# Scratch space for the element squares of the final RMS norm on the scalar engine

A Trainium2 kernel in raw Bass, reviewed for correctness before it was run.

## The reference

~~~python
import math
import jax, jax.numpy as jnp
from jax import lax
import numpy as np
D_MODEL = 1024
BATCH = 1
SEQ = 256
DEPTH = 1
DEC_BATCH = 8
DEC_SEQ = 1
PAST_LEN = 2048
PAGE_SIZE = 128
D_CONV = D_MODEL
CONV_W = 3
N_RET_HEADS = 4
RET_DK = D_MODEL // N_RET_HEADS
RET_DV = 2 * RET_DK
RET_QK = N_RET_HEADS * RET_DK
RET_VDIM = N_RET_HEADS * RET_DV
RET_CHUNK = 128
ROPE_BASE = 10000.0
N_EXPERTS = 32
TOP_K = 4
D_FF = D_MODEL
SWIGLU_ALPHA = 1.702
SWIGLU_LIMIT = 7.0
EXPERT_BLOCK = 128
NORM_EPS = 1e-5
SPLIT_WIDTHS = (D_CONV, D_CONV, D_CONV, RET_QK, RET_QK, RET_VDIM, RET_VDIM, D_MODEL, D_MODEL)
N_IN_COLS = sum(SPLIT_WIDTHS)
kernel_name = "hybrid_conv_retention_moe_step"
def rmsnorm(x, g):
    x32 = x.astype(jnp.float32)
    y = x32 * lax.rsqrt(jnp.mean(x32 * x32, axis=-1, keepdims=True) + NORM_EPS)
    return (y * g.astype(jnp.float32)).astype(x.dtype)
def rotary(x, pos):
    half = x.shape[-1] // 2
    inv = ROPE_BASE ** (-jnp.linspace(0.0, 1.0, half, dtype=jnp.float32))
    ang = pos.astype(jnp.float32)[:, None] * inv[None, :]
    cos = jnp.cos(ang)[None, :, None, :]
    sin = jnp.sin(ang)[None, :, None, :]
    x32 = x.astype(jnp.float32)
    x1, x2 = x32[..., :half], x32[..., half:]
    return jnp.concatenate([x1 * cos - x2 * sin, x1 * sin + x2 * cos], axis=-1)
def retention_chunkwise(q, k, v, s0):
    B, L, H, DK = q.shape
    DV = v.shape[-1]
    C = math.gcd(L, RET_CHUNK)
    n = L // C
    log_g = jnp.log1p(-jnp.exp2(-5.0 - jnp.arange(H, dtype=jnp.float32)))
    pos = jnp.arange(C, dtype=jnp.float32)
    diff = pos[:, None] - pos[None, :]
    decay_mask = jnp.where(diff >= 0, jnp.exp(jnp.maximum(diff, 0.0)[None] * log_g[:, None, None]), 0.0)
    q_decay = jnp.exp((pos + 1.0)[None, :] * log_g[:, None])[..., None]
    k_decay = jnp.exp((C - 1.0 - pos)[None, :] * log_g[:, None])[..., None]
    chunk_decay = jnp.exp(C * log_g)[:, None, None]
    def to_chunks(t):
        return t.reshape(B, n, C, H, t.shape[-1]).transpose(1, 0, 3, 2, 4)
    qc, kc, vc = to_chunks(q), to_chunks(k), to_chunks(v.astype(jnp.float32))
    def step(S, inp):
        qb, kb, vb = inp
        scores = jnp.einsum('bhqd,bhkd->bhqk', qb, kb) * decay_mask
        intra = jnp.einsum('bhqk,bhkv->bhqv', scores, vb)
        cross = jnp.einsum('bhqd,bhdv->bhqv', qb * q_decay, S)
        S_new = chunk_decay * S + jnp.einsum('bhkd,bhkv->bhdv', kb * k_decay, vb)
        return S_new, intra + cross
    s_final, out = lax.scan(step, s0.astype(jnp.float32), (qc, kc, vc))
    out = out.transpose(1, 0, 3, 2, 4).reshape(B, L, H, DV)
    return out, s_final.astype(s0.dtype)
def short_conv(u, buf, w):
    L = u.shape[1]
    full = jnp.concatenate([buf.astype(u.dtype), u], axis=1)
    y = w[0] * full[:, 0:L]
    for i in range(1, CONV_W):
        y = y + w[i] * full[:, i:i + L]
    return y, full[:, -(CONV_W - 1):]
def mixer(xn, pos, conv_buf, ret_state, w_in, conv_w, w_a, w_b, w_o):
    B, L, _ = xn.shape
    proj = jnp.einsum('bld,dc->blc', xn, w_in)
    idx = [int(i) for i in np.cumsum(SPLIT_WIDTHS)[:-1]]
    cb, cc, ch, q, k, v, g, ga, gb = jnp.split(proj, idx, axis=-1)
    conv_out, conv_new = short_conv(cc * ch, conv_buf, conv_w)
    o_a = jnp.einsum('blc,cd->bld', cb * conv_out, w_a)
    qh = rotary(q.reshape(B, L, N_RET_HEADS, RET_DK), pos)
    kh = rotary(k.reshape(B, L, N_RET_HEADS, RET_DK), pos) * (RET_DK ** -0.5)
    vh = v.reshape(B, L, N_RET_HEADS, RET_DV)
    r, ret_new = retention_chunkwise(qh, kh, vh, ret_state)
    r = r * lax.rsqrt(jnp.mean(r * r, axis=-1, keepdims=True) + NORM_EPS)
    r = (jax.nn.silu(g.astype(jnp.float32)) * r.reshape(B, L, RET_VDIM)).astype(xn.dtype)
    o_b = jnp.einsum('blv,vd->bld', r, w_b)
    merged = jax.nn.sigmoid(ga) * o_a + jax.nn.sigmoid(gb) * o_b
    return jnp.einsum('bld,de->ble', merged, w_o), conv_new, ret_new
def expert_ffn(xb, w1, b1, w2, b2):
    h = xb @ w1 + b1
    gate, up = h[:, :D_FF], h[:, D_FF:]
    gate = jnp.minimum(gate, SWIGLU_LIMIT)
    up = jnp.clip(up, -SWIGLU_LIMIT, SWIGLU_LIMIT)
    glu = gate * jax.nn.sigmoid(SWIGLU_ALPHA * gate)
    return ((up + 1.0) * glu) @ w2 + b2
def moe_ffn(x, w_router, b_router, w_e1, b_e1, w_e2, b_e2):
    shp = x.shape
    xt = x.reshape(-1, D_MODEL)
    T = xt.shape[0]
    logits = xt.astype(jnp.float32) @ w_router.astype(jnp.float32) + b_router.astype(jnp.float32)
    top_vals, top_idx = lax.top_k(logits, TOP_K)
    gates = jax.nn.softmax(top_vals, axis=-1)
    TK = T * TOP_K
    flat_e = top_idx.reshape(TK)
    order = jnp.argsort(flat_e, stable=True)
    sorted_e = flat_e[order]
    counts = jnp.zeros((N_EXPERTS,), jnp.int32).at[flat_e].add(1)
    padded = (counts + EXPERT_BLOCK - 1) // EXPERT_BLOCK * EXPERT_BLOCK
    pad_end = jnp.cumsum(padded)
    pad_start = pad_end - padded
    start = jnp.cumsum(counts) - counts
    dest = pad_start[sorted_e] + jnp.arange(TK, dtype=jnp.int32) - start[sorted_e]
    n_blocks = -(-TK // EXPERT_BLOCK) + N_EXPERTS
    rows = n_blocks * EXPERT_BLOCK
    token_of = (order // TOP_K).astype(jnp.int32)
    row_token = jnp.zeros((rows,), jnp.int32).at[dest].set(token_of)
    block_expert = jnp.minimum(
        jnp.searchsorted(pad_end, jnp.arange(n_blocks, dtype=jnp.int32) * EXPERT_BLOCK, side='right'),
        N_EXPERTS - 1).astype(jnp.int32)
    xb = xt[row_token].reshape(n_blocks, EXPERT_BLOCK, D_MODEL)
    def run_block(args):
        blk, e = args
        return expert_ffn(blk, w_e1[e], b_e1[e], w_e2[e], b_e2[e])
    yb = lax.map(run_block, (xb, block_expert)).reshape(rows, D_MODEL)
    y_assign = yb[dest] * gates.reshape(TK)[order][:, None].astype(x.dtype)
    y = jnp.zeros((T, D_MODEL), x.dtype).at[token_of].add(y_assign.astype(x.dtype))
    return y.reshape(shp)
def layer(x, pos, conv_buf, ret_state, norm1, w_in, conv_w, w_a, w_b, w_o,
          norm2, w_router, b_router, w_e1, b_e1, w_e2, b_e2):
    m, conv_new, ret_new = mixer(rmsnorm(x, norm1), pos, conv_buf, ret_state, w_in, conv_w, w_a, w_b, w_o)
    h = x + m
    h = h + moe_ffn(rmsnorm(h, norm2), w_router, b_router, w_e1, b_e1, w_e2, b_e2)
    return h, conv_new, ret_new
def setup_inputs(seed: int = 0) -> dict:
    key = jax.random.key(seed)
    ks = jax.random.split(key, 20)
    f32 = jnp.float32
    nrm = lambda k, s, sc: jax.random.normal(k, s, f32) * sc
    return {
        "x_prompt": nrm(ks[0], (BATCH, SEQ, D_MODEL), 1.0),
        "x_sample": nrm(ks[1], (DEC_BATCH, DEC_SEQ, D_MODEL), 1.0),
        "state_conv": nrm(ks[2], (DEPTH, DEC_BATCH, CONV_W - 1, D_CONV), 0.5),
        "state_ret": nrm(ks[3], (DEPTH, DEC_BATCH, N_RET_HEADS, RET_DK, RET_DV), 0.1),
        "norm1": 1.0 + nrm(ks[4], (DEPTH, D_MODEL), 0.02),
        "w_in": nrm(ks[5], (DEPTH, D_MODEL, N_IN_COLS), D_MODEL ** -0.5),
        "conv_w": nrm(ks[6], (DEPTH, CONV_W, D_CONV), CONV_W ** -0.5),
        "w_a": nrm(ks[7], (DEPTH, D_CONV, D_MODEL), D_CONV ** -0.5),
        "w_b": nrm(ks[8], (DEPTH, RET_VDIM, D_MODEL), RET_VDIM ** -0.5),
        "w_o": nrm(ks[9], (DEPTH, D_MODEL, D_MODEL), D_MODEL ** -0.5),
        "norm2": 1.0 + nrm(ks[10], (DEPTH, D_MODEL), 0.02),
        "w_router": nrm(ks[11], (DEPTH, D_MODEL, N_EXPERTS), D_MODEL ** -0.5),
        "b_router": nrm(ks[12], (DEPTH, N_EXPERTS), 0.01),
        "w_e1": nrm(ks[13], (DEPTH, N_EXPERTS, D_MODEL, 2 * D_FF), D_MODEL ** -0.5),
        "b_e1": nrm(ks[14], (DEPTH, N_EXPERTS, 2 * D_FF), 0.02),
        "w_e2": nrm(ks[15], (DEPTH, N_EXPERTS, D_FF, D_MODEL), D_FF ** -0.5),
        "b_e2": nrm(ks[16], (DEPTH, N_EXPERTS, D_MODEL), 0.02),
        "norm_f": 1.0 + nrm(ks[17], (D_MODEL,), 0.02),
    }
def reference(x_prompt, x_sample, state_conv, state_ret, norm1, w_in, conv_w, w_a, w_b, w_o,
              norm2, w_router, b_router, w_e1, b_e1, w_e2, b_e2, norm_f):
    B, L = x_prompt.shape[0], x_prompt.shape[1]
    pos_p = jnp.arange(L, dtype=jnp.int32)
    pos_s = PAST_LEN + jnp.arange(x_sample.shape[1], dtype=jnp.int32)
    h_p, h_s = x_prompt, x_sample
    conv_p_l, ret_p_l, conv_s_l, ret_s_l = [], [], [], []
    for l in range(DEPTH):
        conv0 = jnp.zeros((B, CONV_W - 1, D_CONV), x_prompt.dtype)
        ret0 = jnp.zeros((B, N_RET_HEADS, RET_DK, RET_DV), state_ret.dtype)
        h_p, cp, rp = layer(h_p, pos_p, conv0, ret0, norm1[l], w_in[l], conv_w[l], w_a[l], w_b[l], w_o[l],
                            norm2[l], w_router[l], b_router[l], w_e1[l], b_e1[l], w_e2[l], b_e2[l])
        h_s, cs, rs = layer(h_s, pos_s, state_conv[l], state_ret[l], norm1[l], w_in[l], conv_w[l], w_a[l],
                            w_b[l], w_o[l], norm2[l], w_router[l], b_router[l], w_e1[l], b_e1[l], w_e2[l], b_e2[l])
        conv_p_l.append(cp); ret_p_l.append(rp); conv_s_l.append(cs); ret_s_l.append(rs)
    y_prompt = rmsnorm(h_p, norm_f)
    y_sample = rmsnorm(h_s, norm_f)
    conv_prompt = jnp.stack(conv_p_l)
    ret_prompt = jnp.stack(ret_p_l)
    conv_sample = jnp.stack(conv_s_l)
    ret_sample = jnp.stack(ret_s_l)
    return (y_prompt, y_sample, conv_prompt, ret_prompt, conv_sample, ret_sample)
_drawn_inputs = setup_inputs
def setup_inputs(seed=0):
    import zlib
    import numpy as np
    out = dict(_drawn_inputs(seed))
    spreads = {}
    factors = {'b_router': 2.813, 'b_e1': 5.501, 'b_e2': 6.277, 'norm_f': 2.87}
    for name, (base, spread) in spreads.items():
        noise = np.random.default_rng([zlib.crc32(name.encode()), seed]).standard_normal(out[name].shape)
        drawn = base * np.exp(spread * noise) if base else spread * noise
        out[name] = __import__('jax').numpy.asarray(drawn.astype(out[name].dtype))
    for name, factor in factors.items():
        out[name] = (out[name] * factor).astype(out[name].dtype)
    return out
~~~

## The kernel before

This version passed the check below.

Parts that the change does not touch are left out, as marked.

~~~python
import concourse.bass as bass
from concourse import mybir
from contextlib import ExitStack
import numpy as np
F32 = mybir.dt.float32
BF16 = mybir.dt.bfloat16
I32 = mybir.dt.int32
ALU = mybir.AluOpType
ACT = mybir.ActivationFunctionType
AX = mybir.AxisListType
D = 1024
LP = 256
NS = 8
T = LP + NS
TT = 3
ROWS = (128, 128, NS)
KD = D // 128
H = 4
DK = D // H
DV = 2 * DK
NV = DV // 128
PAST = 2048
E = 32
TOP = 4
SLOTS = 64
PAIRS = E // 2
MAX_ROUNDS = -(-T // SLOTS)
ALPHA = 1.702
LIMIT = 7.0
EPS = 1e-5
PRIMED = 1
ADDS = 5
ADD_BANKS = (3, 6, 7, 4, 2)
TURN_BANKS = (5, 3)
Y_BANKS = (4, 2)
ADD_TILES = ((0, 0), (0, 1), (1, 0), (1, 1))
TILE_ORDER = (2, 0, 1)
SPLITS = ((0, 2, 0, D), (0, 0, 0, D), (1, 2, 0, D), (1, 0, 0, D),
          (0, 1, 0, D // 2), (0, 1, D // 2, D), (1, 1, 0, D // 2), (1, 1, D // 2, D))
RANKED = 4096.0
RING = 12
CH = 2048
MIXER_CHUNKS = 5 * RING
# ... lines 44 to 46 left out
PAIR_CHUNKS = 2 * (W1_CHUNKS + W2_CHUNKS)
WIDE = W1_KS * 2 * D
SLOT_CHUNKS = WIDE // CH
RING_SLOTS = RING // SLOT_CHUNKS
WIDE_SLOTS = RING_SLOTS + 2
FIRST_ORDER = (0, 1, 2, 3, 6, 4, 5, 7, 8, 9, 10, 11)
COUNTED = PAIR_CHUNKS - 4
SPARE_PAIRS = 2
SPARE_PARTS = 5
QUARTERS = 4
QUARTER_BANKS = (2, 0, 1, 2)
C_ID = 0
C_TRI = C_ID + 128
C_KDEC = C_TRI + 128
C_SLOT = C_KDEC + 2 * H
C_THR = C_SLOT + SLOTS
C_PICK = C_THR + MAX_ROUNDS
C_COS = C_PICK + E + 2
C_SIN, C_COSK, C_SINK = C_COS + T, C_COS + 2 * T, C_COS + 3 * T
C_MASK = C_COS + 4 * T
N_CONST = C_MASK + H * LP
TABLE_PARTS = (0, C_COS, C_MASK, N_CONST)
W_CB, W_CC, W_CH, W_Q, W_K, W_V, W_G, W_GA, W_GB = (0, 1024, 2048, 3072, 4096, 5120, 7168, 9216, 10240)
# ... lines 70 to 136 left out
FILLING, ROUND_FILLINGS = round_of_fillings()
LOOP_FILLINGS = 2 * PAIR_CHUNKS // WIDE_SLOTS
# ... lines 139 to 164 left out
PROJ_BANKS = 3
RS_BANK, TURN_BANK, SUM_BANK = 3, 4, 5
DEFERRED = (2, 3)
STEP_EVERY = 6.2
SUMMED = 4
VALUES_TO_STEP = 18.0
CONV_ORDER = (("cc", 0), ("ch", 0), ("cc", 1), ("cb", 0), ("ch", 1))
# ... lines 172 to 266 left out
    use("count", 1)
    for i, h in enumerate(DEFERRED):
        use(("st", h, 0), (0, 3)[i])
        use(("st", h, 1), (4, 2)[i])
    return plan, count
def build(nc, a, o):
    order = mixer_order()
    plan, uses = bank_plan(order)
    ctx = ExitStack()
    with ctx:
        def sb(name, shape, dt=F32):
            return ctx.enter_context(nc.sbuf_tensor(name, shape, dt))
        def sem(name):
            return ctx.enter_context(nc.semaphore(name))
        ring = sb("ring", [128, RING, CH])
        hx = sb("hx", [128, TT, D])
        cst = sb("cst", [128, N_CONST])
        par = sb("par", [128, KD, N_PAR])
        ones = sb("ones", [128, 128])
        stat = sb("stat", [128, 16])
        sums3 = sb("sums3", [128, 2, QUARTERS + 2])
        router = sb("router", [128, KD, E])
        router_b = sb("router_b", [128, E])
        rg = sb("rg", [128, 2, TT, E + 2])
        rgc = sb("rgc", [128, 2, TT, 2])
        rounds_i = sb("rounds_i", [128, 1], I32)
        hs = sb("hs", [128, D // 4])
        arena = sb("arena", [128, 21700])
        def view(at, *dims):
            n = int(np.prod(dims))
            assert at + n <= 21700
            v = arena[:, at:at + n]
            if len(dims) == 2:
                v = v.rearrange("p (a b) -> p a b", a=dims[0])
            if len(dims) == 3:
                v = v.rearrange("p (a b c) -> p a b c", a=dims[0], b=dims[1])
            return v
        xnT = view(0, KD, T)
        xsT = view(2112, KD, 32)
        rT = view(2368, H * NV, T)
        x_raw = view(2368, KD, T)
        x_gained = view(4480, KD, T)
        x_squares = view(10816, KD, T)
        cos_r, sin_r = view(15100, T), view(15364, T)
        sg = view(6592, 2, 4, T)
        qT = view(8704, 4, T)
        kT = view(9760, 4, T)
        rot = view(10816, 4, T)
        v_sb = view(11872, 2, DV)
        values = [v_sb, v_sb, v_sb, view(14000, 2, DV)]
        vs_sb = view(12896, 128)
        ktok = view(13024, 2, DK)
        sc = view(13536, 384)
        st = view(14000, 2, DV)
        sq = view(15100, NV, T)
        rinv = view(16160, T)
        rq = hx[:, 0:2, :].rearrange("p a (b v) -> p (a b) v", b=2)
        one_col = view(21576, 63)
        qv = view(21640, 2, 2 * NS)
        ks = view(17448, 2, 2 * NS)
        S = [view(17480 + 1024 * n, 2, DV) for n in range(3)]
        vb = [view(20552 + 512 * n, DV) for n in range(2)]
        cc = view(8704, 4, T)
        U = view(9760, 4, T + 2)
        cv = view(10824, 4, T)
        aT = view(11880, KD, T)
        ctok = view(14000, D)
        merged = view(6592, KD, T)
        gas = merged
        gbs = view(8704, KD, T)
        xn2 = [view(0, D), cst[:, C_COS:C_COS + D], view(1024, D)]
        hT = view(8704, KD, T)
        ws = view(0, D)
        route = view(14400, 20, E)
        squares2 = [view(10816, D), view(10816 + 3 * D // 2, D), view(18144, D)]
        xp = view(10816, 3 * 2 * D // 2).bitcast(BF16).rearrange("p (t n d) -> p t n d", n=3, t=2)
        spare = [hx[:, 2, :], view(15072, D), cst[:, C_COS + D:C_COS + 2 * D]]
        spare_low, spare_high = view(17120, 512), view(19168, 512)
        v_kept = [view(15072, 2, DV), view(16096, 2, DV)]
        k_kept = [view(17120, 2, DK), view(17632, 2, DK)]
        st_kept = [view(18144, 2, DV), cst[:, C_COS:C_COS + D].rearrange("p (k v) -> p k v", k=2)]
        xps = view(13888, D // 2).bitcast(BF16)
        P = view(2048, TT * 2 * SLOTS // 2).bitcast(BF16).rearrange("p (t s) -> p t s", s=SLOTS)
        Pg = view(14400, TT * 2, SLOTS)
        pick = view(2240, SLOTS).bitcast(BF16).rearrange("p (e s) -> p e s", e=2)
        xgT = view(0, KD, 128)
        gcl = view(1024, 512)
        ucl = view(1536, 512)
        sig = view(17632, 512)
        acts = ucl
        squares3 = view(10816, 5, 256)
        y_gained = view(16096, D // 2)
        actT = view(16096, 2, 512)
        ysb = view(18144, D)
        pgT = view(21344, LP + 32)
        n2b = cst[:, C_COS + D:C_COS + 2 * D]
        b2 = view(17148, D)
        b1 = view(18172, 2 * D)
        bp = view(20320, D).bitcast(BF16)
        P32 = view(10560, 2, SLOTS)
        bp2 = view(19808, D // 2).bitcast(BF16)
        bias_rest = view(10816, 2 * D)
        bias_part = view(12864, D).bitcast(BF16)
        wide_slots = [ring[:, 2 * SLOT_CHUNKS * n:2 * SLOT_CHUNKS * (n + 1), :].rearrange("p a n -> p (a n)")
                      for n in range(RING_SLOTS // 2)] + [view(2368, 2 * WIDE)]
        slots = [wide_slots[n // 2][:, WIDE * (n % 2):WIDE * (n % 2 + 1)] for n in range(WIDE_SLOTS)]
        same_row, nfs, nfb = slots[0][:, 0:128], slots[0][:, 128:384], slots[0][:, 384:384 + D]
        tri_b = sb("tri_b", [128, 128], BF16)
        ones_b = sb("ones_b", [128, 128], BF16)
        sel_b = sb("sel_b", [128, TT, E], BF16)
        rs_t = sb("rs_t", [128, 128])
        sample_part = view(10816 + 3 * D // 2, 3 * D // 2).bitcast(BF16).rearrange("p (n d) -> p n d", n=3)
        psum = [ctx.enter_context(nc.psum_tensor(f"bank{n}", [128, 512], F32)) for n in range(8)]
        cos, sin = cst[:, C_COS:C_COS + T], cst[:, C_SIN:C_SIN + T]
        cosk, sink = cst[:, C_COSK:C_COSK + T], cst[:, C_SINK:C_SINK + T]
        ident = cst[:, C_ID:C_ID + 128]
        tri = cst[:, C_TRI:C_TRI + 128]
        slot_no = cst[:, C_SLOT:C_SLOT + SLOTS]
        def mask(h, n):
            return cst[:, C_MASK + h * LP:C_MASK + h * LP + n]
        v_kept_dram = nc.dram_tensor("v_kept", (len(DEFERRED), 128, 2, DV), F32, kind="Internal").ap()
        k_kept_dram = nc.dram_tensor("k_kept", (len(DEFERRED), 128, 2, DK), F32, kind="Internal").ap()
        v_dram = nc.dram_tensor("v_decode", (H, NS, DV), F32, kind="Internal").ap()
        chunk = [sem(f"chunk{n}") for n in range(RING)]
        slot_in = [chunk[SLOT_CHUNKS * n] for n in range(RING_SLOTS)] + [sem("rT_slot_in"), sem("merged_slot_in")]
        slot_base = [MIXER_CHUNKS // RING] * RING_SLOTS + [0, 0]
        chunk_used = sem("chunk_used")
        piece = [[chunk[SLOT_CHUNKS * ((W2_FS - 1) * c + n) + 1] for n in range(W2_FS - 1)] for c in range(W2_CHUNKS)] \
            + [[sem(f"piece{c}_{n}") for n in range(W2_FS - 1)] for c in range(W2_CHUNKS)]
        piece_base = [MIXER_CHUNKS // RING] * W2_CHUNKS + [0] * W2_CHUNKS
        quarter_done, quarter_combined, quarter_added = sem("quarter_done"), sem("quarter_combined"), sem("quarter_added")
        quarter_lo, quarter_hi, quarter_squared = sem("quarter_lo"), sem("quarter_hi"), sem("quarter_squared")
        filled = [sem(f"filled{n}") for n in range(8)]
        emptied = [sem(f"emptied{n}") for n in range(8)]
        x_in = [sem(f"x_in{t}") for t in range(TT)]
        cst_in = [sem(f"cst_in{n}") for n in range(3)]
        par_in, router_in, router_ready, row0_out = sem("par_in"), sem("router_in"), sem("router_ready"), sem("row0_out")
        const_set = sem("const_set")
        raw_in = [sem(f"raw_in{n}") for n in range(2)]
        first_w = [[sem(f"first_w{j}_{n}") for n in range(2)] for j in range(3)]
        x_squared, x_summed, xg_ready, xn_ready = sem("x_squared"), sem("x_summed"), sem("xg_ready"), sem("xn_ready")
        xsT_ready = sem("xsT_ready")
        dve = sem("dve")
        qk_ready = sem("qk_ready")
        vs_out = [sem("vs_out0"), sem("vs_out1")]
        gate_sig, st_out = sem("gate_sig"), sem("st_out")
        qs_ready = sem("qs_ready")
        S_in = [sem(f"S_in{n}") for n in range(3)]
        S_out = [sem(f"S_out{n}") for n in range(3)]
        vb_in = [sem(f"vb_in{n}") for n in range(2)]
        S_scaled, S_new, S_read = sem("S_scaled"), sem("S_new"), sem("S_read")
        rq_half, rq_ready, rq_used = sem("rq_half"), sem("rq_ready"), sem("rq_used")
        sq_ready, sq_half, sq_sum = sem("sq_ready"), sem("sq_half"), sem("sq_sum")
        rT_ready, ctok_out, merged_ready = sem("rT_ready"), sem("ctok_out"), sem("merged_ready")
        saved, kept_in, kept_read = sem("saved"), sem("kept_in"), sem("kept_read")
        kept_out = sem("kept_out")
        spare_in = sem("spare_in")
        prepared = sem("prepared")
        late_in = sem("late_in")
        sumsq2, mean2, root2 = sem("sumsq2"), sem("mean2"), sem("root2")
        part_ready, rest_ready, parts_zero = sem("part_ready"), sem("rest_ready"), sem("parts_zero")
        h_decode, xps_ready = sem("h_decode"), sem("xps_ready")
        xn2_ready, below_max, gate_exp = sem("xn2_ready"), sem("below_max"), sem("gate_exp")
        selected, routed, rounds_ready = sem("selected"), sem("routed"), sem("rounds_ready")
        first_hot = sem("first_hot")
        cols_ready, pick_ready, pick_read, P_ready = sem("cols_ready"), sem("pick_ready"), sem("pick_read"), sem("P_ready")
        gathered, xg_lo, xg_hi = sem("gathered"), sem("xg_lo"), sem("xg_hi")
        pg_turned, pgT_ready = sem("pg_turned"), sem("pgT_ready")
        up_done, g_clip, u_clip, sig_ready, ug_ready, act_ready = (sem("up_done"), sem("g_clip"), sem("u_clip"),
                                                                   sem("sig_ready"), sem("ug_ready"), sem("act_ready"))
        act_turned, actT_ready, down_done = sem("act_turned"), sem("actT_ready"), sem("down_done")
        y_ready, y_hi_ready = sem("y_ready"), sem("y_hi_ready")
        combined, added, round_done = sem("combined"), sem("added"), sem("round_done")
        hs_zero, hs_ready, tail_in, pad_zero = sem("hs_zero"), sem("hs_ready"), sem("tail_in"), sem("pad_zero")
        hs_squared, hs_summed, hs_root, hs_inv, hs_out = (sem("hs_squared"), sem("hs_summed"), sem("hs_root"), sem("hs_inv"),
                                                          sem("hs_out"))
        mean3, root3, inv3 = sem("mean3"), sem("root3"), sem("inv3")
        gained, y_scaled, y_last, y_out = sem("gained"), sem("y_scaled"), sem("y_last"), sem("y_out")
        block = ctx.enter_context(nc.Block())
        def fill(pe, name):
            bank, n = plan[name]
# ... lines 448 to 461 left out
        def was_filled(eng, name):
            bank, n = plan[name]
            eng.wait_ge(filled[bank], n)
        by_quarter = hx[:, 0:2, :].rearrange("p t (c q n) -> p t c q n", c=2, q=QUARTERS)
        def quarter_is_done(eng, r, it, q):
            if q % 2 == 0:
# ... lines 468 to 478 left out
        def _(sp):
# ... lines 480 to 609 left out
            for j in range(4):
                sp.dma_start(o["y_sample"][:, 0, 256 * j:256 * (j + 1)], hs[32 * j:32 * j + NS, :]).then_inc(y_out, 16)
            sp.wait_ge(y_scaled, 1)
            sp.dma_start(o["y_prompt"][0, 0:128, :], hx[:, 0, :]).then_inc(y_out, 16)
# ... lines 614 to 618 left out
        def _(pool):
            pool.memset(stat[:, :], 1.0).then_inc(const_set, 1)
            pool.memset(ones[:, :], 1.0).then_inc(const_set, 1)
            pool.memset(rg[:, :, :, :], 0.0).then_inc(const_set, 1)
# ... lines 623 to 626 left out
            pool.memset(ones_b[:, :], 1.0).then_inc(const_set, 1)
            pool.memset(hs[:, :], 0.0).then_inc(hs_zero, 1)
            src = a["state_ret"][0]
            total = H * NS
# ... lines 631 to 719 left out
        def _(ac):
            for primed in (xg_lo,):
                ac.sem_inc(primed, PRIMED)
            ac.wait_ge(const_set, 1)
            ac.activation(stat[:, 13:14], stat[:, 12:13], ACT.Sqrt)
            for half in range(2):
                ac.wait_ge(raw_in[half], 16)
                ac.activation(x_squares[:, 4 * half:4 * half + 4, :], x_raw[:, 4 * half:4 * half + 4, :], ACT.Square)\
                    .then_inc(x_squared, 1)
            bank = read(ac, "x_sums")
            empties(ac.activation(rinv[:, :], bank[:, 0:T], ACT.Sqrt, scale=1.0 / D, bias=stat[:, 15:16]), "x_sums")
            for event in order:
                what, *which = event
# ... lines 733 to 799 left out
                elif what == "sqr":
# ... lines 801 to 803 left out
                    if h >= 1:
                        was_filled(ac, ("ss", h - 1))
                    ac.activation(sq[:, :, :], rT[:, NV * h:NV * (h + 1), :], ACT.Square).then_inc(sq_ready, 1)
                elif what == "ss":
                    bank = read(ac, event)
                    if h >= 1:
                        ac.wait_ge(rT_ready, h)
                    empties(ac.activation(rinv[:, :], bank[:, 0:T], ACT.Sqrt, scale=1.0 / DV, bias=stat[:, 15:16]), event)
                elif what == "ct":
                    bank = read(ac, event)
                    if h == 0:
                        was_filled(ac, ("out", H - 1, 1))
                        ac.wait_ge(saved, 32 * len(DEFERRED))
                    empties(ac.activation(ctok[0:NS + 2, 512 * h:512 * (h + 1)], bank[0:NS + 2, :], ACT.Copy), event)
                    if h == 1:
                        for g in range(2):
                            was_read(ac, ("ct", g))
                        ac.dma_start(o["conv_prompt"][0, 0], ctok[0:2, :]).then_inc(ctok_out, 16)
                        ac.dma_start(o["conv_sample"][0, :, 1, :], ctok[2:2 + NS, :]).then_inc(ctok_out, 16)
                elif what == "proj":
                    (name, g), j = which
                    if name == "g":
                        bank = read(ac, event)
                        if j == 0 and g >= 2:
                            ac.wait_ge(rT_ready, g - 1)
                        ac.activation(sg[:, g % 2, j, :], bank[:, 0:T], ACT.Sigmoid).then_inc(gate_sig, 1)
                    elif name == "cc":
                        bank = read(ac, event)
                        if g == 1:
                            was_read(ac, ("proj", ("ch", 0), j))
                        empties(ac.activation(cc[:, j, :], bank[:, 0:T], ACT.Copy), event)
                    elif name in ("ga", "gb"):
                        bank = read(ac, event)
                        if name == "ga" and j == 0:
                            ac.wait_ge(rT_ready, H - 1 + g)
                        if (name, g, j) == ("gb", 0, 0):
                            was_filled(ac, ("proj", ("wa", 1), 3))
                        dst = (gas if name == "ga" else gbs)[:, 4 * g + j, :]
                        empties(ac.activation(dst, bank[:, 0:T], ACT.Sigmoid), event)
            def norm2(t):
                n = ROWS[t]
                ac.activation(squares2[t][0:n, :], hx[0:n, t, :], ACT.Square, accum_out=stat[0:n, t:t + 1]).then_inc(sumsq2, 1)
                ac.wait_ge(mean2, TILE_ORDER.index(t) + 1)
                ac.activation(stat[:, 6 + t:7 + t], stat[:, 3 + t:4 + t], ACT.Sqrt).then_inc(root2, 1)
            def split(part, t, lo=0, hi=D):
                n = ROWS[t]
                if part == 0:
                    ac.wait_ge(xn2_ready, TILE_ORDER.index(t) + 1 + (1 if lo else 0))
                else:
                    ac.wait_ge(rest_ready, SPLITS.index((0, t, lo, hi)) + 1)
                dst = xp[:, t, part, lo:hi] if t < 2 else sample_part[0:n, part, :]
                ac.activation(dst, xn2[t][0:n, lo:hi], ACT.Copy).then_inc(part_ready, 1)
            use = ("wo", 2, 0)
            bank = read(ac, use)
            for j in range(4):
                ins = ac.activation(ws[0:NS, 256 * j:256 * (j + 1)], bank[32 * j:32 * j + NS, 0:256], ACT.Copy)
            empties(ins, use)
            ac.wait_ge(h_decode, 1)
            norm2(2)
            ac.wait_ge(hs_zero, 1)
            for j in range(4):
                ac.activation(hs[32 * j:32 * j + NS, :], hx[0:NS, 2, 256 * j:256 * (j + 1)], ACT.Copy).then_inc(hs_ready, 1)
            for c in range(2):
                was_read(ac, ("wo", 0, c))
            norm2(0)
            ac.wait_ge(parts_zero, 1)
            split(0, 2)
            split(0, 0)
            bank = read(ac, ("hT", 0, 1))
            empties(ac.activation(hT[:, 4:8, 0:128], bank[:, :].rearrange("p (k q) -> p k q", k=4), ACT.Copy), ("hT", 0, 1))
            split(1, 2)
            split(1, 0)
            ac.wait_ge(rest_ready, SPLITS.index((1, 2, 0, D)) + 1)
            ac.wait_ge(part_ready, SPLITS.index((1, 2, 0, D)) + 1)
            for part in range(3):
                ac.activation(xps[32 * part:32 * part + NS, :], sample_part[0:NS, part, :], ACT.Copy).then_inc(xps_ready, 1)
            for c in range(2):
                was_read(ac, ("wo", 1, c))
            ac.wait_ge(xps_ready, 3)
            norm2(1)
            split(0, 1, 0, D // 2)
            split(0, 1, D // 2, D)
            def low_half(g):
                ac.wait_ge(gathered, 2 * g + (1 + PRIMED))
                ac.activation(xgT[:, 0:4, :], psum[6][:, :].rearrange("p (k s) -> p k s", k=4), ACT.Copy).then_inc(xg_lo, 1)
            def state_half(i, g):
                ac.activation(st_kept[i][:, g, :], read(ac, ("st", DEFERRED[i], g))[:, :], ACT.Copy).then_inc(kept_read, 1)
            ac.wait_ge(xn2_ready, 4)
            state_half(0, 0)
            state_half(0, 1)
            low_half(0)
            ac.wait_ge(below_max, 1)
            ac.activation(route[:, 3:6, :], route[:, 3:6, :], ACT.Exp).then_inc(gate_exp, 1)
            split(1, 1, 0, D // 2)
            split(1, 1, D // 2, D)
            ac.wait_ge(rest_ready, len(SPLITS))
            state_half(1, 0)
            state_half(1, 1)
            ac.wait_ge(rounds_ready, 1)
            rounds = ac.value_load(rounds_i[0:1, 0:1], min_val=1, max_val=MAX_ROUNDS)
            ac.wait_ge(kept_out, 16)
            def square(t, q):
                ac.activation(squares3[:, 2 * (q % 2) + t, :].rearrange("p (c n) -> p c n", c=2), by_quarter[:, t, :, q, :],
                              ACT.Square, accum_out=sums3[:, t, q:q + 1]).then_inc(quarter_squared, 1)
            with ac.Fori(0, rounds) as r:
                def expert_pair(pair, last=False):
                    it = r * PAIRS + pair
                    ac.wait_ge(pg_turned, it + (1 + PRIMED))
                    ac.wait_ge(pad_zero, 1)
                    ac.activation(pgT[:, 0:T], psum[TURN_BANKS[0]][:, 0:T], ACT.Copy).then_inc(pgT_ready, 1)
                    for e in range(2):
                        ac.wait_ge(g_clip, 2 * it + e + 1)
                        ac.activation(sig, gcl, ACT.Sigmoid, scale=ALPHA).then_inc(sig_ready, 1)
                        if e == 0:
                            low_half(it + 1)
                        elif last:
                            ac.activation(stat[:, 13:14], stat[:, 12:13], ACT.Sqrt)
                        ac.wait_ge(act_turned, 2 * it + e + 1)
                        ac.activation(actT[:, e, :], psum[TURN_BANKS[e]][:, :], ACT.Copy).then_inc(actT_ready, 1)
                    for e in range(1 if last else 2):
                        ac.wait_ge(down_done, 2 * it + e + 1)
                        ac.activation(ysb[SLOTS * e:SLOTS * (e + 1), 512:1024], psum[Y_BANKS[e]][64:128, :], ACT.Copy)\
                            .then_inc(y_hi_ready, 1)
                    if not last:
                        return
                    for q in range(QUARTERS):
                        quarter_is_done(ac, r, it, q)
                        ac.activation(ysb[64:128, 512 + 128 * q:512 + 128 * (q + 1)], psum[QUARTER_BANKS[q]][64:128, 128 * q:128 * (q + 1)],
                                      ACT.Copy).then_inc(quarter_hi if q < QUARTERS - 1 else y_hi_ready, 1)
                        if q in (1, 2):
                            for t in range(2):
                                ac.wait_ge(quarter_added, 4 * r + 2 * (q - 1) + t + 1)
                                square(t, q - 1)
                with ac.Fori(0, PAIRS - 1) as pair:
                    expert_pair(pair)
                expert_pair(PAIRS - 1, last=True)
            for t in range(2):
                ac.wait_ge(added, ADDS * PAIRS * rounds + t + 1)
                square(t, 2)
            ac.wait_ge(added, ADDS * PAIRS * rounds + 3)
            ac.activation(squares3[:, 4, :], hs[:, :], ACT.Square, accum_out=stat[:, 4:5]).then_inc(hs_squared, 1)
            for t in range(2):
                ac.wait_ge(added, ADDS * PAIRS * rounds + t + 4)
                square(t, 3)
                ac.wait_ge(mean3, 1)
                ac.wait_ge(quarter_squared, 4 * rounds + 2 + t + 1)
                ac.activation(stat[:, 8 + t:9 + t], sums3[:, t, 3:4], ACT.Sqrt, scale=1.0 / D,
                              bias=sums3[:, t, 5:6]).then_inc(root3, 1)
                if t == 0:
                    ac.wait_ge(hs_summed, 1)
                    ac.activation(stat[:, 7:8], psum[3][:, 0:1], ACT.Sqrt, scale=1.0 / D, bias=stat[:, 15:16]).then_inc(hs_root, 1)
            ac.wait_ge(inv3, 2)
            ac.wait_ge(gained, 1)
            ac.activation(y_gained, y_gained, ACT.Copy, scale=stat[:, 11:12]).then_inc(y_last, 1)
            ac.wait_ge(y_last, 1)
            ac.dma_start(o["y_prompt"][0, 128:256, 512:D], y_gained).then_inc(y_out, 16)
            ac.wait_ge(row0_out, 16)
            ac.wait_ge(st_out, 16 * (H - len(DEFERRED)))
        @block.vector
        def _(v):
            steps = [0]
            for primed in (P_ready, xg_hi):
                v.sem_inc(primed, PRIMED)
            v.sem_inc(added, ADDS)
            def own(ins):
                steps[0] += 1
                ins.then_inc(dve, 1)
            def settle():
                v.wait_ge(dve, steps[0])
            def prepare_experts():
                v.wait_ge(router_in, 32)
                v.tensor_tensor(router[:, :, :], router[:, :, :], par[:, :, R_NORM2:R_NORM2 + 1].to_broadcast([128, KD, E]),
                                ALU.mult).then_inc(router_ready, 1)
                v.wait_ge(late_in, 48)
                was_filled(v, ("proj", ("wa", 1), 3))
                v.wait_ge(ctok_out, 32)
                for bias, parts, n in ((b1, bp, 2 * D), (b2, bp2, D)):
                    own(v.memset(parts[3 * E:128, :], 0.0))
                    src = bias[0:E, :]
                    for part in range(3):
                        own(v.tensor_copy(bias_part[0:E, 0:n], src))
                        settle()
                        if part < 2:
                            own(v.tensor_tensor(bias_rest[0:E, 0:n], src, bias_part[0:E, 0:n], ALU.subtract))
                        own(v.tensor_copy(parts[E * part:E * (part + 1), :], bias_part[0:E, 0:n]))
                        settle()
                        src = bias_rest[0:E, 0:n]
                v.sem_inc(prepared, 1)
            def mean_to(src, dst, out_sem):
                v.tensor_scalar(dst, src, 1.0 / D, EPS, ALU.mult, ALU.add).then_inc(out_sem, 1)
            v.wait_ge(const_set, 7)
            own(v.memset(stat[:, 15:16], EPS))
            v.wait_ge(par_in, 16)
            for k in range(KD):
                if k % 4 == 0:
                    v.wait_ge(raw_in[k // 4], 16)
                v.tensor_scalar(x_gained[:, k, :], x_raw[:, k, :], par[:, k, R_NORM:R_NORM + 1], None, ALU.mult).then_inc(xg_ready, 1)
            v.wait_ge(x_squared, 2)
            own(v.tensor_tensor(x_squares[:, 0:4, :], x_squares[:, 0:4, :], x_squares[:, 4:8, :], ALU.add))
            settle()
            own(v.tensor_tensor(x_squares[:, 0:2, :], x_squares[:, 0:2, :], x_squares[:, 2:4, :], ALU.add))
            settle()
            v.tensor_tensor(x_squares[:, 0, :], x_squares[:, 0, :], x_squares[:, 1, :], ALU.add).then_inc(x_summed, 1)
            was_read(v, "x_sums")
            own(v.reciprocal(rinv[:, :], rinv[:, :]))
            settle()
            v.wait_ge(cst_in[1], 16)
            own(v.tensor_tensor(cos_r, cos, rinv[:, :], ALU.mult))
            own(v.tensor_tensor(sin_r, sin, rinv[:, :], ALU.mult))
            settle()
            def normalize():
                v.wait_ge(xg_ready, KD)
                v.tensor_tensor(xnT[:, :, :], x_gained[:, :, :], rinv.rearrange("p (o t) -> p o t", o=1).to_broadcast([128, KD, T]),
                                ALU.mult).then_inc(xn_ready, 1)
                v.wait_ge(xn_ready, 1)
                v.tensor_copy(xsT[:, :, 0:NS], xnT[:, :, LP:T]).then_inc(xsT_ready, 1)
            def rotate(event):
                _, (name, g), j = event
                dst, cs, sn = (qT, cos, sin) if name == "q" else (kT, cosk, sink)
                if (name, g) == ("q", 0):
                    cs, sn = cos_r, sin_r
                lo, hi = ("proj", (name, g), j - 1), event
                x1, x2 = read(v, lo)[:, 0:T], read(v, hi)[:, 0:T]
                own(v.tensor_tensor(rot[:, 0, :], x1, cs, ALU.mult))
                own(v.tensor_tensor(rot[:, 1, :], x2, sn, ALU.mult))
                empties(v.tensor_tensor(rot[:, 2, :], x1, sn, ALU.mult), lo)
                empties(v.tensor_tensor(rot[:, 3, :], x2, cs, ALU.mult), hi)
                settle()
                was_read(v, lo)
                was_read(v, hi)
                v.tensor_tensor(dst[:, j - 1, :], rot[:, 0, :], rot[:, 1, :], ALU.subtract).then_inc(qk_ready, 1)
# ... lines 1035 to 1177 left out
            def logits(t):
                n = ROWS[t]
                return v.scalar_tensor_tensor(L[0:n, t, :], psum[plan[bank_of_logits(t)][0]][0:n, E * t:E * (t + 1)],
                                              stat[0:n, 9 + t:10 + t], router_b[0:n, :], ALU.mult, ALU.add)
            def choose(tiles, some):
                kth = top8[:, some, TOP - 1:TOP].to_broadcast([128, len(tiles), E])
# ... lines 1184 to 1194 left out
            def scaled(t, lo, hi):
                n = ROWS[t]
                v.scalar_tensor_tensor(xn2[t][0:n, lo:hi], hx[0:n, t, lo:hi], stat[0:n, 9 + t:10 + t], n2b[0:n, lo:hi],
                                       ALU.mult, ALU.mult).then_inc(xn2_ready, 1)
            for t in TILE_ORDER:
# ... lines 1200 to 1230 left out
                v.wait_ge(sumsq2, TILE_ORDER.index(t) + 1)
                mean_to(stat[:, t:t + 1], stat[:, 3 + t:4 + t], mean2)
                v.wait_ge(root2, TILE_ORDER.index(t) + 1)
                own(v.reciprocal(stat[:, 9 + t:10 + t], stat[:, 6 + t:7 + t]))
                settle()
                if t != 1:
# ... lines 1237 to 1309 left out
            def add_results(n):
                v.wait_ge(combined, ADDS * n + 1)
                v.tensor_tensor(hs[:, :], hs[:, :], psum[ADD_BANKS[0]][:, 0:256], ALU.add).then_inc(added, 1)
                for i, (t, c) in enumerate(ADD_TILES):
                    v.wait_ge(combined, ADDS * n + (i + 2))
# ... lines 1315 to 1342 left out
            def add_quarter(r, it, q):
                for t in range(2):
                    if q < 2:
                        v.wait_ge(quarter_combined, 4 * r + 2 * q + t + 1)
                    else:
                        v.wait_ge(combined, ADDS * it + (1 if q == 2 else 4) + t)
                    v.tensor_tensor(by_quarter[:, t, :, q, :], by_quarter[:, t, :, q, :],
                                    bank_of_quarter(t, q).rearrange("p (c n) -> p c n", c=2),
                                    ALU.add).then_inc(quarter_added if q < 2 else added, 1)
            def last_columns(r, it):
# ... lines 1353 to 1358 left out
                v.wait_ge(combined, ADDS * it + 3)
                v.tensor_tensor(hs[:, :], hs[:, :], psum[ADD_BANKS[0]][:, 0:256], ALU.add).then_inc(added, 1)
                add_quarter(r, it, QUARTERS - 1)
                v.wait_ge(added, ADDS * it + 2 * ADDS)
# ... lines 1363 to 1374 left out
            v.wait_ge(hs_root, 1)
            v.reciprocal(stat[:, 14:15], stat[:, 7:8]).then_inc(hs_inv, 1)
            v.wait_ge(hs_inv, 1)
            v.scalar_tensor_tensor(hs[:, :], hs[:, :], stat[:, 14:15], nfs, ALU.mult, ALU.mult).then_inc(hs_out, 1)
            for t, n in ((0, D), (1, D // 2)):
                v.wait_ge(root3, t + 1)
                v.reciprocal(stat[:, 10 + t:11 + t], stat[:, 8 + t:9 + t]).then_inc(inv3, 1)
                v.wait_ge(inv3, t + 1)
                v.scalar_tensor_tensor(hx[:, t, 0:n], hx[:, t, 0:n], stat[:, 10 + t:11 + t], nfb[:, 0:n],
                                       ALU.mult, ALU.mult).then_inc(y_scaled, 1)
        @block.tensor
        def _(pe):
# ... lines 1387 to 1803 left out
            with pe.Fori(0, rounds) as r:
# ... lines 1805 to 1810 left out
                expert_pair(r, PAIRS - 1, PAIRS - 1)
            pe.wait_ge(hs_squared, 1)
            pe.wait_ge(tail_in, 32)
            pe.matmul(psum[3][:, 0:1], same_row, stat[:, 4:5], start=True, stop=True).then_inc(hs_summed, 1)
INPUTS = ["x_prompt", "x_sample", "state_conv", "state_ret", "norm2",
          "w_router", "b_router", "b_e1", "b_e2", "norm_f"]
OUTPUTS = [("y_prompt", (1, LP, D)), ("y_sample", (NS, 1, D)), ("conv_prompt", (1, 1, 2, D)),
           ("ret_prompt", (1, 1, H, DK, DV)), ("conv_sample", (1, NS, 2, D)), ("ret_sample", (1, NS, H, DK, DV))]
def kernel(**inputs):
# ... lines 1820 to 1829 left out
    a = {n: nc.dram_tensor(f"in_{n}", x.shape, F32, kind="ExternalInput").ap() for n, x in arrays.items()}
    o = {n: nc.dram_tensor(f"out_{n}", s, F32, kind="ExternalOutput").ap() for n, s in OUTPUTS}
# ... lines 1832 to 1835 left out
~~~

## The change

The final norm needs only the row sums that each `ACT.Square` leaves through `accum_out`; the squared elements themselves are thrown away. The change gives all of these activations one 256-column scratch at arena column 14784, between the `Pg` tile and the spare weights. The five slots at 10816 lay over `xp`, the normalised tokens that every round's gather reads. With the new place, `xp` stays whole however many rounds the expert loop runs.

~~~diff
--- before.py
+++ after.py
@@ -353,9 +353,9 @@
         gcl = view(1024, 512)
         ucl = view(1536, 512)
         sig = view(17632, 512)
         acts = ucl
-        squares3 = view(10816, 5, 256)
+        squares3 = view(14784, 256)
         y_gained = view(16096, D // 2)
         actT = view(16096, 2, 512)
         ysb = view(18144, D)
         pgT = view(21344, LP + 32)
@@ -902,9 +902,9 @@
             ac.wait_ge(rounds_ready, 1)
             rounds = ac.value_load(rounds_i[0:1, 0:1], min_val=1, max_val=MAX_ROUNDS)
             ac.wait_ge(kept_out, 16)
             def square(t, q):
-                ac.activation(squares3[:, 2 * (q % 2) + t, :].rearrange("p (c n) -> p c n", c=2), by_quarter[:, t, :, q, :],
+                ac.activation(squares3.rearrange("p (c n) -> p c n", c=2), by_quarter[:, t, :, q, :],
                               ACT.Square, accum_out=sums3[:, t, q:q + 1]).then_inc(quarter_squared, 1)
             with ac.Fori(0, rounds) as r:
                 def expert_pair(pair, last=False):
                     it = r * PAIRS + pair
@@ -940,9 +940,9 @@
             for t in range(2):
                 ac.wait_ge(added, ADDS * PAIRS * rounds + t + 1)
                 square(t, 2)
             ac.wait_ge(added, ADDS * PAIRS * rounds + 3)
-            ac.activation(squares3[:, 4, :], hs[:, :], ACT.Square, accum_out=stat[:, 4:5]).then_inc(hs_squared, 1)
+            ac.activation(squares3, hs[:, :], ACT.Square, accum_out=stat[:, 4:5]).then_inc(hs_squared, 1)
             for t in range(2):
                 ac.wait_ge(added, ADDS * PAIRS * rounds + t + 4)
                 square(t, 3)
                 ac.wait_ge(mean3, 1)
~~~

## The check

The check is the build for the chip, then a run in the instruction-level simulator with its race detector on. The run must end, and the outputs must be finite and agree with the reference within bounds. The ways it can end:

A. it passes
B. a data race: two accesses to the same memory (SBUF, PSUM or DRAM) that nothing orders, a PSUM bank conflict among them
C. a semaphore race: a wait that different increments can meet, or an increment or clear that is not ordered with a wait and can change what the wait sees
D. deadlock or hang: instructions wait on each other for ever, whether the build finds the cycle, the simulator stops, or the run times out
E. NaN or inf turns up in an output or on the way
F. wrong values: finite, but they differ from the reference by more than the check allows
G. a read of memory that was never written or still holds another tile's data, or an access out of bounds
H. the build refuses the kernel: no space, an operand or instruction that the hardware rules do not allow, or a check of the builder such as low-precision accumulation
I. the chip stops the program with an error

## The review, before the run

**Placement.** The new `view(14784, 256)` covers columns 14784 to 15040.
- `Pg = view(14400, TT * 2, SLOTS)` ends at 14400 + 384 = 14784. `spare[1]` and `v_kept[0]` begin at 15072, and `xps` ends at 14400. None overlaps.
- `route = view(14400, 20, E)` ends at exactly 15040, so the scratch is its last eight rows. On the vector engine, routing finishes before the expert loop. The first `square` waits for `quarter_added`, which the vector engine raises in the last pair of a round, long after routing.
- `ctok`, `st` and `values[3]` at 14000 also reach into the range. They belong to the mixer, and `ctok_out` is awaited in `prepare_experts`.

The old place, 10816 to 12096, lay inside `xp` (10816 to 13888). A second round would have gathered from overwritten tokens, so the move is sound on that point.

**Shapes and values.** `squares3.rearrange("p (c n) -> p c n", c=2)` gives [128, 2, 128], which matches `by_quarter[:, t, :, q, :]`. The `hs` square is [128, 256]. Nothing reads the scratch. The sums go to separate columns, `sums3[:, t, q:q + 1]` and `stat[:, 4:5]`. No uninitialised read or numeric change appears.

**Semaphores.** No increment or wait changed. `quarter_squared` still gets four per round and four after the loop, and the wait `4 * rounds + 2 + t + 1` is still met by the matching `square(t, 3)`. No new deadlock is possible.

**Writes to the one scratch.** This place deserves the least trust. Before, the slot was `2 * (q % 2) + t`, with slot 4 for `hs`. Now all nine squares write the same 256 columns, so each pair of neighbours needs an order.

- `square(0, 0)` to `square(1, 0)`: the only wait between them is `ac.wait_ge(quarter_added, 4 * r + 2 * (q - 1) + t + 1)`. The vector engine raises it after adding quarter 0 for t = 1. That add needs `quarter_combined`, which does not depend on `square(0, 0)`.
- `square(1, 0)` to `square(0, 1)`: the add of quarter 1 depends on the `quarter_hi` copy that the scalar engine issued before the quarter 0 squares. Nothing carries their completion back.
- `square(0, 1)` to `square(1, 1)`, and `square(0, 2)` to `square(1, 2)` to the `hs` square: the waits are again on vector adds that do not follow the previous square.
- `square(0, 3)` may start after the `hs` square with only `added` between them.

In the old slots, a reuse was two quarters apart. There a chain does exist: `square(t, 0)`, then the quarter 2 copy raising `quarter_hi`, the combine, the vector add, `added`, then `square(t, 2)`. The same holds from `square(t, 1)` through `y_hi_ready` to `square(t, 3)`. The old four slots plus one separated those writes that have no chain.

Program order on one engine is what remains. The Trainium skill's page "ScalarE: Activation LUTs" says that back-to-back ACTIVATEs overlap by about 93 ns, so issue order alone does not show that the earlier one has finished.

The kernel elsewhere treats hazards within this engine as needing a semaphore. `ac.wait_ge(xps_ready, 3)` stands before `norm2(1)`, whose `squares2[1]` covers `sample_part`, which the same engine has just read. A detector that tracks bytes would report the overlapping writes although the values are discarded.

**What could make it pass.** If the detector treats two writes by one in-order engine as ordered, the scratch is harmless, because the sums come from the accumulator. No visible line of the earlier version relies on that rule.

**Chances.** A 0.27, B 0.68, C 0.01, D 0.01, E 0.005, F 0.01, G 0.005, H 0.01, I 0.00.

Forecast: B

## The result

The version failed with a data race.

~~~text
RaceCondition: Single-core race (core 0)
WRITE(arena) without proper synchronization with prior op WRITE(arena) which is Activation instruction #337, but this WRITE is only synchronized with Activation instructions through #335.
Prior Instruction I-1742 : ACT Activation wait:S[quarter_added]>=R[Activation_tmp_1739] out=[dt.float32@arena_set+14784:[[21700, 128], [1, 256]], dt.float32@sums3_set:[[12, 128], [1, 1]]] in=[dt.float32@hx_set:[[3072, 128], [512, 2], [1, 128]], 0, 1, 0] func=ActivationFunctionType.Square  update:S[quarter_squared]++1
Current Instruction I-1746 : ACT Activation wait:S[quarter_added]>=R[Activation_tmp_1743] out=[dt.float32@arena_set+14784:[[21700, 128], [1, 256]], dt.float32@sums3_set+6:[[12, 128], [1, 1]]] in=[dt.float32@hx_set+1024:[[3072, 128], [512, 2], [1, 128]], 0, 1, 0] func=ActivationFunctionType.Square  update:S[quarter_squared]++1
~~~

## The repair

A later version passed the same check. Against the failing version:

~~~diff
--- before.py
+++ after.py
@@ -348,39 +348,40 @@
         xps = view(13888, D // 2).bitcast(BF16)
         P = view(2048, TT * 2 * SLOTS // 2).bitcast(BF16).rearrange("p (t s) -> p t s", s=SLOTS)
         Pg = view(14400, TT * 2, SLOTS)
         pick = view(2240, SLOTS).bitcast(BF16).rearrange("p (e s) -> p e s", e=2)
         xgT = view(0, KD, 128)
         gcl = view(1024, 512)
         ucl = view(1536, 512)
         sig = view(17632, 512)
         acts = ucl
-        squares3 = view(14784, 256)
         y_gained = view(16096, D // 2)
         actT = view(16096, 2, 512)
         ysb = view(18144, D)
         pgT = view(21344, LP + 32)
         n2b = cst[:, C_COS + D:C_COS + 2 * D]
         b2 = view(17148, D)
         b1 = view(18172, 2 * D)
         bp = view(20320, D).bitcast(BF16)
         P32 = view(10560, 2, SLOTS)
         bp2 = view(19808, D // 2).bitcast(BF16)
         bias_rest = view(10816, 2 * D)
         bias_part = view(12864, D).bitcast(BF16)
         wide_slots = [ring[:, 2 * SLOT_CHUNKS * n:2 * SLOT_CHUNKS * (n + 1), :].rearrange("p a n -> p (a n)")
                       for n in range(RING_SLOTS // 2)] + [view(2368, 2 * WIDE)]
         slots = [wide_slots[n // 2][:, WIDE * (n % 2):WIDE * (n % 2 + 1)] for n in range(WIDE_SLOTS)]
         same_row, nfs, nfb = slots[0][:, 0:128], slots[0][:, 128:384], slots[0][:, 384:384 + D]
+        squares3 = view(10816, 5, 256)
         tri_b = sb("tri_b", [128, 128], BF16)
         ones_b = sb("ones_b", [128, 128], BF16)
         sel_b = sb("sel_b", [128, TT, E], BF16)
         rs_t = sb("rs_t", [128, 128])
+        unused_squares = [part.bitcast(BF16) for part in (view(14784, 128), view(14912, 128), view(19680, 128), rs_t[:, :])]
         sample_part = view(10816 + 3 * D // 2, 3 * D // 2).bitcast(BF16).rearrange("p (n d) -> p n d", n=3)
         psum = [ctx.enter_context(nc.psum_tensor(f"bank{n}", [128, 512], F32)) for n in range(8)]
         cos, sin = cst[:, C_COS:C_COS + T], cst[:, C_SIN:C_SIN + T]
         cosk, sink = cst[:, C_COSK:C_COSK + T], cst[:, C_SINK:C_SINK + T]
         ident = cst[:, C_ID:C_ID + 128]
         tri = cst[:, C_TRI:C_TRI + 128]
         slot_no = cst[:, C_SLOT:C_SLOT + SLOTS]
         def mask(h, n):
             return cst[:, C_MASK + h * LP:C_MASK + h * LP + n]
@@ -897,19 +898,20 @@
             split(1, 1, 0, D // 2)
             split(1, 1, D // 2, D)
             ac.wait_ge(rest_ready, len(SPLITS))
             state_half(1, 0)
             state_half(1, 1)
             ac.wait_ge(rounds_ready, 1)
             rounds = ac.value_load(rounds_i[0:1, 0:1], min_val=1, max_val=MAX_ROUNDS)
             ac.wait_ge(kept_out, 16)
             def square(t, q):
-                ac.activation(squares3.rearrange("p (c n) -> p c n", c=2), by_quarter[:, t, :, q, :],
+                dst = unused_squares[2 * q + t] if q < 2 else squares3[:, 2 * (q - 2) + t, :]
+                ac.activation(dst.rearrange("p (c n) -> p c n", c=2), by_quarter[:, t, :, q, :],
                               ACT.Square, accum_out=sums3[:, t, q:q + 1]).then_inc(quarter_squared, 1)
             with ac.Fori(0, rounds) as r:
                 def expert_pair(pair, last=False):
                     it = r * PAIRS + pair
                     ac.wait_ge(pg_turned, it + (1 + PRIMED))
                     ac.wait_ge(pad_zero, 1)
                     ac.activation(pgT[:, 0:T], psum[TURN_BANKS[0]][:, 0:T], ACT.Copy).then_inc(pgT_ready, 1)
                     for e in range(2):
                         ac.wait_ge(g_clip, 2 * it + e + 1)
@@ -935,19 +937,19 @@
                                 ac.wait_ge(quarter_added, 4 * r + 2 * (q - 1) + t + 1)
                                 square(t, q - 1)
                 with ac.Fori(0, PAIRS - 1) as pair:
                     expert_pair(pair)
                 expert_pair(PAIRS - 1, last=True)
             for t in range(2):
                 ac.wait_ge(added, ADDS * PAIRS * rounds + t + 1)
                 square(t, 2)
             ac.wait_ge(added, ADDS * PAIRS * rounds + 3)
-            ac.activation(squares3, hs[:, :], ACT.Square, accum_out=stat[:, 4:5]).then_inc(hs_squared, 1)
+            ac.activation(squares3[:, 4, :], hs[:, :], ACT.Square, accum_out=stat[:, 4:5]).then_inc(hs_squared, 1)
             for t in range(2):
                 ac.wait_ge(added, ADDS * PAIRS * rounds + t + 4)
                 square(t, 3)
                 ac.wait_ge(mean3, 1)
                 ac.wait_ge(quarter_squared, 4 * rounds + 2 + t + 1)
                 ac.activation(stat[:, 8 + t:9 + t], sums3[:, t, 3:4], ACT.Sqrt, scale=1.0 / D,
                               bias=sums3[:, t, 5:6]).then_inc(root3, 1)
                 if t == 0:
                     ac.wait_ge(hs_summed, 1)
~~~

## Which parts matter

Each of these was run through the same check:

- only the part of the repair at lines 374 to 374 (from `tri_b = sb("tri_b", [128, 128], BF16)`) of the failing version: was refused by the build ("ValueError: Input dims and shape must have the same length. input_dims = [["p"], ["c", "n"]], input_shape = [128, 5, 256] /   line 720, in build: @block.scalar /   line 940, in _: expert_pair(PAIRS - 1, last=True)")
- only the part of the repair at lines 378 to 378 (from `sample_part = view(10816 + 3 * D // 2, 3 * D // 2).bitcast(BF16).rearr`) of the failing version: failed with a data race, as before
- only the part of the repair at lines 944 to 944 (from `ac.activation(squares3, hs[:, :], ACT.Square, accum_out=stat[:, 4:5]).`) of the failing version: was refused by the build ("IndexError: too many indices for AP: access pattern is 2-dimensional, but 3 were indexed /   line 1832, in kernel: build(nc, a, o) /   line 719, in build: @block.scalar")
- the repair without its part at lines 357 to 357 (from `squares3 = view(14784, 256)`) of the failing version: passed the check
- the repair without its part at lines 906 to 906 (from `ac.activation(squares3.rearrange("p (c n) -> p c n", c=2), by_quarter[`) of the failing version: was refused by the build ("ValueError: Input dims and shape must have the same length. input_dims = [["p"], ["c", "n"]], input_shape = [128, 5, 256] /   line 720, in build: @block.scalar /   line 940, in _: expert_pair(PAIRS - 1, last=True)")
- the repair without its part at lines 944 to 944 (from `ac.activation(squares3, hs[:, :], ACT.Square, accum_out=stat[:, 4:5]).`) of the failing version: was refused by the build ("AssertionError: activation free size mismatch: AP[0] has 1280 elements per partition, AP[1] has 256 elements per partition /   line 1834, in kernel: build(nc, a, o) /   line 720, in build: @block.scalar")

## Why

**The fault.** The change gives every discarded block of the final norm's squares one destination. `squares3 = view(14784, 256)` replaces five slots, and `square(t, q)` now writes `squares3.rearrange("p (c n) -> p c n", c=2)` whatever `t` and `q` are.

In the last pair of a round, the quarter loop with `q` equal to 1 issues two squares in a row on the scalar engine. `square(0, 0)` waits for `quarter_added` at `4 * r + 1`, and `square(1, 0)` waits for `4 * r + 2`. The vector engine raises both counts after its adds for quarter 0. Those adds wait for `quarter_combined`, and nothing on that path waits for `square(0, 0)`. The second square may therefore start writing before the first is known to have finished.

**The tool message.** Both instructions write `arena_set+14784` for 256 columns.
- The prior one has accumulator output `sums3_set` at offset 0 and input `hx_set` at offset 0, so it is `t` = 0, `q` = 0.
- The current one has offsets 6 and 1024. `sums3` has rows of `QUARTERS + 2` = 6, so it is `t` = 1, `q` = 0.

The detector says the current write is synchronized only through #335, while the prior one is #337. If that count covers activations alone, #336 is the copy for quarter 1 and #335 the copy for quarter 0. Those fit the semaphore path: quarter 0's copy, the combine, the add, `quarter_added`. The lines that would confirm the middle of that path are left out.

**Why the earlier layout passed.** The slot was `2 * (q % 2) + t`, plus slot 4 for `hs`. Neighbouring squares never shared bytes, and a slot came back no sooner than two quarters later. Later copies by the scalar engine, and the adds that depend on them, lie in between. That version passed.

**The repair.** Squares with `q < 2` go to four destinations in `unused_squares`, indexed `2 * q + t`. Each is 128 columns seen as 256 BF16 elements. Squares with `q` of 2 or 3 go to four slots of the restored `squares3 = view(10816, 5, 256)`, and the `hs` square goes to slot 4. Nine squares now have nine destinations, so the unordered overlapping writes are gone. This is a cure, not a way of hiding them.

The BF16 destinations save space. The row sums still leave through `accum_out` into `sums3`. The five slots lie over `xp` but are now written only after the round loop.

**What the part runs decide.**
- Deleting the old definition does not matter: the repair without it passed, because the later definition replaces the name.
- Adding `unused_squares` alone still raced, since nothing writes there yet.
- The remaining single parts, and the repair without the line in `square` or without the `hs` line, were refused over shapes. They show that these lines must change together with the five-slot view. They do not rank the lines by their effect on the race.

**Not settled.** The detector stopped at the first pair, so which other neighbours race with one buffer is not shown. One more wait before each later square, on the count that the square before it raises (`quarter_squared`, or `hs_squared` after the `hs` square), would also order the writes to a single buffer (not run). The number of rounds in the run is not shown, so reuse of `unused_squares` across rounds is not demonstrated.

## On a chip

By the code, the overlapping writes would probably do no harm on a chip: nothing reads the scratch, and each square puts its sum in a column of its own. The objection here is the checker's. This rests on the code alone; no chip run is shown.

## The review in hindsight

The forecast was right. The deciding step was to take the squares that now share a destination and ask, for each neighbouring pair, what orders the two. For "`square(0, 0)` to `square(1, 0)`" it found only the wait on `quarter_added`, and saw that the `quarter_combined` behind that add "does not depend on `square(0, 0)`". That is exactly the pair in the tool message.

It also explained the old slots: reuse two quarters apart has a chain, while the neighbours it lists have none. And it kept the discarded values apart from the detector's view, which tracks bytes.

Small gaps: its list of pairs skips `square(1, 1)` to `square(0, 2)` and to the next round's `square(0, 0)`, and it skips `square(0, 3)` to `square(1, 3)`, which the scalar engine's own wait on `quarter_squared` orders. The result does not turn on them.

## What to carry to other kernels

When several scratch slots are merged into one, check every pair of consecutive writers, even if all run on one engine and nothing reads the data. The race detector here did not accept the scalar engine's program order as ordering two writes. A wait on another engine helps only if that engine's work depends on the earlier write or, as in the layout that passed before the change, on a later instruction of the engine that made it. Give neighbouring dead outputs separate bytes, as the passing versions do.
